# A change to a kernel

A Trainium2 kernel in raw Bass. Each change is traced through the code before it is run; then its result is given, and at the end why.

## The inputs

From the reference program:

~~~python
D_MODEL = 1024
BATCH = 1
SEQ = 256
DEPTH = 2
HEAD_DIM = 64
N_SB = 6
N_DSA = 6
N_IDX = 8
IDX_DIM = 64
TOPK_MAX = 256
N_HG = 4
HG_DK = 128
HG_DV = 64
D_FF = 4 * D_MODEL
ROPE_THETA = 500000.0
ROT_DIM = HEAD_DIM // 4
Q_BLOCK = 128
HG_CHUNK = 64
EPS = 1e-6
F_MIN = 1e-12
NEG = -1e30
W_SB = N_SB * HEAD_DIM
W_DSA = N_DSA * HEAD_DIM
W_HF = N_HG * HG_DK
W_HV = N_HG * HG_DV
IDX_SCALE = (IDX_DIM * N_IDX) ** -0.5
SPLITS = (W_SB, W_SB, W_SB,
          W_DSA, HEAD_DIM, HEAD_DIM,
          N_IDX * IDX_DIM, IDX_DIM, N_IDX,
          W_HF, W_HF, W_HV, W_HV,
          D_MODEL, D_MODEL, D_MODEL)
D_IN = sum(SPLITS)
DEPTH_2 = 1
MEM_LEN = 256
GRID_W = 64
NA_HEADS = D_MODEL // (2 * HEAD_DIM)
NA_WIN_ROWS = 8
NA_WIN_COLS = 16
DIL_PAIRS = ((128, 1), (512, 4), (2048, 16))
DIL_GROUPS = len(DIL_PAIRS)
DIL_HEADS_PER_GROUP = D_MODEL // (4 * HEAD_DIM)
DIL_HEADS = DIL_GROUPS * DIL_HEADS_PER_GROUP
DIL_BLOCK = 128
MEM_HEADS = 4
T5_BUCKETS = 32
T5_MAX_DIST = 1024
def setup_inputs(seed=0):
    out = dict(first_inputs(seed))
    for name, value in second_inputs(seed + 1).items():
        if name != "x":
            out[name + "_2"] = value
    return out
def setup_inputs(seed=0):
    import zlib
    import numpy as np
    out = dict(_drawn_inputs(seed))
    spreads = {}
    factors = {'norm_mix': 3.234,
     'qn_dsa': 5.829,
     'kn_dsa': 6.961,
     'hgrn_lb': 3.562,
     'hgrn_onorm': 4.469,
     'g_mix_2': 8.0,
     'qk_gain_2': 4.251,
     't5_table_2': 4.041,
     'g_mem_2': 8.0,
     'b_r1_2': 64.0,
     'b_r2_2': 34.768,
     'na_rpb_2': 4.558,
     'g_ffn_2': 8.0}
    for name, (base, spread) in spreads.items():
        noise = np.random.default_rng([zlib.crc32(name.encode()), seed]).standard_normal(out[name].shape)
        drawn = base * np.exp(spread * noise) if base else spread * noise
        out[name] = jnp.asarray(drawn.astype(out[name].dtype))
    for name, factor in factors.items():
        out[name] = (out[name] * factor).astype(out[name].dtype)
    return out
~~~

## The kernel

This version passes the check below. Parts that the changes do not touch are left out, as marked.

~~~python
import math
from contextlib import ExitStack
import numpy as np
import concourse.bass as bass
from concourse import mybir
F32 = mybir.dt.float32
U32 = mybir.dt.uint32
ALU = mybir.AluOpType
ACT = mybir.ActivationFunctionType
AX = mybir.AxisListType
P = 128
T = 256
NT = T // P
D = 1024
KD = D // P
# ... lines 16 to 37 left out
GRID = 64
N_EXP, N_GRP, EPG = 32, 4, 8
# ... lines 40 to 43 left out
QUADS = N_EXP // 4
# ... lines 45 to 61 left out
def chunks_of_layer(l):
# ... lines 63 to 69 left out
    return [((l, key), 0 if key == "kv" else l, name, r0, 8, c0, w) for key, name, r0, c0, w in c]
def chunks_of_block2():
    c = [(("p", j), "w_in_2", 0, 512 * j, 512) for j in P_ORDER]
    c += [(("wo", j), "w_out_2", 0, 512 * j, 512) for j in range(2)]
    return [((2, key), 0, name, r0, 8, c0, w) for key, name, r0, c0, w in c]
# ... lines 75 to 151 left out
class Banks:
# ... lines 153 to 157 left out
    def give(self, key, long=False, told=True):
# ... lines 159 to 164 left out
        self.give_at(key, b, told)
    def give_at(self, key, b, told=True):
        assert key not in self.at, key
        self.at[key] = (b, self.uses[b], self.fulls[b] if told else None)
        self.uses[b] += 1
        self.fulls[b] += told
    def bank(self, key):
        return self.at[key][0]
    def full(self, key):
        b, _, f = self.at[key]
        return self.full_sem[b], f + 1
    def freed(self, key):
        b, u, _ = self.at[key]
        return self.free_sem[b], u + 1
# ... lines 179 to 181 left out
def build(nc, a, out):
    ctx = ExitStack()
    with ctx:
        ctx.enter_context(nc.allow_non_contiguous_dma(reason="parameter columns of a few KiB"))
        def sb(name, shape, dt=F32):
            return ctx.enter_context(nc.sbuf_tensor(name, shape, dt))
        def sem(name):
            return ctx.enter_context(nc.semaphore(name))
# ... lines 190 to 339 left out
        X = Cutter(region, REGION)
        ffn_squares = X.cut(NT, D)
        xg, yslot = X.cut(KD, P), X.cut(D)
        quad_hid, aTq = X.cut(512), X.cut(4, P)
        gateT = yslot[:, 512:768]
# ... lines 345 to 349 left out
        put = Cutter(region, at_put + 72 + 48 + 192, at_put).cut(T)
# ... lines 351 to 357 left out
                      hT_flat.rearrange("p (e f) -> p e f", e=2)]
        wslot += [None, own_slot[:, :, :]]
        S = Cutter(region, at_six + 4096 + P, at_six)
        aT = [S.cut(4, T) for _ in range(2)]
        gate = [S.cut(T) for _ in range(2)]
        sgm = [S.cut(T) for _ in range(2)]
        hm = [S.cut(T) for _ in range(4)]
        zeros = S.cut(P)
        overflow = sb("overflow", [1, 8], mybir.dt.int32)
        psum = [ctx.enter_context(nc.psum_tensor(f"bank{b}", [P, 512], F32)) for b in range(8)]
        NA_ROW = NA_HEADS * 15 * 31
        kv_dram = nc.dram_tensor("mem_kv_rows", [P, NT * 512], F32, kind="Internal").ap()
        na_dram = nc.dram_tensor("na_bias_rows", [GRID, NA_ROW], F32, kind="Internal").ap()
        t5_row_dram = nc.dram_tensor("t5_rows", [12, 512], F32, kind="Internal").ap()
        t5_dram = nc.dram_tensor("t5_bias_rows", [12, P, 512], F32, kind="Internal").ap()
        gate_dram = nc.dram_tensor("gate_rows", [N_EXP, T], F32, kind="Internal").ap()
        bank_full = [sem(f"bank{b}_full") for b in range(8)]
        bank_free = [sem(f"bank{b}_free") for b in range(8)]
        slot_full = [sem(f"slot{j}_full") for j in range(MSLOTS)]
        (x_late_loaded, first_half_loaded, down_chunk_used, consts_loaded, x_loaded, first_loaded, eps_set, act_step, dve_step, ss_ready, ffn_squared, ffn_summed,
         rs_ready, diag_ready, log1p_ready, exp_z_ready, sp_ready, sba_ready, head_sums, head_std, R_ready, sig_ready, f_ready,
         logf_ready, level_exponents, level_exps, level_ready, o_sums, o_std, og_ready, rel_used, rowmax_ready,
         exps_ready, probs_ready, probsT_used, gates_ready, mix_ready, hid_ready, lb_shifted, lb_exps,
# ... lines 381 to 387 stand in the diff
             "logf_ready level_exponents level_exps level_ready o_sums o_std og_ready rel_used rowmax_ready "
             "exps_ready probs_ready probsT_used gates_ready mix_ready hid_ready lb_shifted lb_exps "
             "mem_loaded kv_stored kv_loaded dense_turned dense_hT t5_loaded t5_masked t5_stored t5_copied bias_loaded seg_squared seg_sums seg_std seg_normed "
# ... lines 391 to 397 stand in the diff
        NCH = len(chunks)
        chunk_at = {c[0]: n for n, c in enumerate(chunks)}
        arrive, slot_total = [], [0] * MSLOTS
        for n, c in enumerate(chunks):
            slot_total[n % SLOTS] += 16 * {"w_br": 3, "w_down": 2}.get(c[2], 1)
            arrive.append((slot_full[n % SLOTS], slot_total[n % SLOTS]))
        exp_arrive = []
        for m in range(QUADS * QCH):
            j = EXP_SLOT[m % MSLOTS]
            slot_total[j] += 32 if j == HALVES else 16
            exp_arrive.append((slot_full[j], slot_total[j]))
        def slot(n):
            return ring[:, n % SLOTS, :, :]
        bk = Banks(bank_full, bank_free)
        last_use = [None] * NCH
        def used(chunk, key):
            last_use[chunk_at[chunk]] = bk.full(key)
        def give_turns(l, name, half):
            for j in (2 * half, 2 * half + 1):
                bk.give((l, name, j))
        for l in range(DEPTH):
            if l == 0:
                give_turns(l, "hT", 0)
# ... lines 421 to 433 left out
            for s in MIX:
# ... lines 435 to 453 left out
                elif s[0] == "u":
                    for h in (2 * s[1], 2 * s[1] + 1):
                        bk.give_at((l, "u", h), bk.bank((l, "z", h)))
# ... lines 457 to 486 left out
            for j, m in enumerate(PRODUCTS):
                bk.give_at((l, "down", m), RING if j == RING else (bk.turn + j) % RING)
# ... lines 489 to 513 left out
        for pair in PAIR_ORDER:
            for i in range(NT):
# ... lines 516 to 519 left out
                elif pair < 6:
                    c0 = P - P * i
                    segs = [(PTt(8 + 2 * g + pair - 4), PTt(14 + 2 * g + pair - 4),
                             heads_of(PPi, 3072 + 256 * g + P * (pair - 4))) for g in range(DIL_G)]
                    bias = [[dil_rows[:, 0:2, 2 * (pair - 4) + hh, c0:c0 + T], dil_rows[:, 2, 2 * (pair - 4) + hh, c0:c0 + T]]
# ... lines 525 to 534 left out
        for st in B2:
# ... lines 536 to 541 left out
            elif st[0] == "dl":
                if st[1] == DIL_UNITS:
                    bk.ring = 4
                    bk.turn = bk.bank((2, "p", P_ORDER[-1], 1)) + 1
# ... lines 546 to 553 left out
            elif st[0] == "w" and st[3] == WO_FIRST:
                _, n, i, _ = st
                if n == 0:
                    bk.give_at((2, "wo", 0, i), 4 + i)
# ... lines 558 to 563 left out
            used((2, ("wo", n)), (2, "wo", n, 1))
        for i in range(NT):
            bk.give((2, "router", i))
        give_turns(2, "h2T", 1)
        bk.give((2, "rank"))
        bk.give_at((2, "gateT"), 7)
        for r in range(4):
            bk.give_at((2, "y", r), 4 + r)
        exp_last, n_used = [], 0
        for q in range(QUADS):
            if q == 0:
                for n in range(2):
                    bk.give_at((2, "xg", 0, n), n)
            for j in range(2):
                bk.give_at((2, "up", q, j), 2 + j)
                for c in range(3):
                    n_used += 1
                    exp_last.append((expert_chunk_used, n_used))
                exp_last.append(bk.full((2, "up", q, j)))
                if j == 0:
                    bk.give_at((2, "put", q), 0)
            if q + 1 < QUADS:
                for n in range(2):
                    bk.give_at((2, "xg", q + 1, n), n)
# ... lines 588 to 593 stand in the diff
            exp_last.append(bk.full((2, "eo", q, 1)))
        ROUNDS = N_EXP // 2
        base2 = list(bk.uses)
        segments = [(mem_kv, 0, 4, 5, 1.0, 0), (PP, 1536, 12, 2, 0.125, 4), (PP, 2304, 12, 3, 1.0, 5),
                    (PP, 3840, 4, 4, 0.125, 7), (PP, 0, 8, 0, 0.125, 0), (PP, 512, 8, 1, 1.0, 1)]
        tiles2 = [(PP, 128 * c) for c in range(8)] + [(PP, 1536 + 128 * c) for c in range(12)] + \
                 [(PP, 3840), (PP, 3968), (kv, 0), (kv, 128)]
        x_there = [[[(x_loaded, 16)] * NT, [(x_late_loaded, 16)] * NT]] + \
            [[[bk.freed((l, w, n, i) if w == "wo" else (l, w, DOWN_THERE[n][i])) for i in range(NT)] for n in range(2)]
             for l, w in ((0, "wo"), (0, "down"), (1, "wo"), (1, "down"), (2, "wo"))]
        mem_there = [[(mem_loaded, 16)] * NT] * 2
        down_done = [[bk.freed((l, "down", m)) for m in PRODUCTS] for l in range(DEPTH)]
        norms = [(x, x_there[0], (0, "hT"), g_mix[:, 0, :], hR, junk_mix),
                 (mem_rows, mem_there, (2, "memT"), g_mem2, memT, junk_mix),
                 (x, x_there[1], (0, "h2T"), g_mlp[:, 0, :], hT, junk_mlp),
                 (x, x_there[2], (1, "hT"), g_mix[:, 1, :], hR, junk_mix),
                 (x, x_there[3], (1, "h2T"), g_mlp[:, 1, :], hT, junk_mlp),
                 (x, x_there[4], (2, "hT"), g_mix2, hT, xn2[:, 0, :]),
                 (x, x_there[5], (2, "h2T"), g_ffn2, hT, ffn_squares[:, 0, :])]
        N_MIX, N_MEM, N_MLP, N_P, N_FFN = (0, 3), 1, (2, 4), 5, 6
        ACT_TURNS = {n: (0, 1) if n in (N_MIX[1], N_P) else (0, 2) for n in range(N_FFN)}
        def hid_done(l, tile):
            return hid_ready, 16 * l + 2 * (tile // 4 + 1)
        def up_weights(l, c):
            w = slot(chunk_at[(l, ("up", c))])
            return [[w[:, 4 * kh:4 * kh + 4, 256 * fh:256 * fh + 256] for kh in range(2)] for fh in range(2)]
        def gate_weights(l, c):
            w = slot(chunk_at[(l, ("g", c))])
            return [[w[:, 4 * kh:4 * kh + 4, 256 * fh:256 * fh + 256] for kh in range(2)] for fh in range(2)]
        def gate_sums(l, c):
            own_, a21 = own_quarters, gate_weights(l, c)[1][0]
            if c == 4:
                return own_[:, 0], own_[:, 1], a21, own_[:, 2]
            return own_[:, 3], low_quarters[:, 0], a21, low_quarters[:, 1]
        def h_quarters():
            return [[hT[:, 4 * kh:4 * kh + 4, P * i:P * i + P] for i in range(NT)] for kh in range(2)]
        def down_weights(l, c4):
            v = slot(chunk_at[(l, ("down", c4))]).rearrange("p (h t n) f -> p h t n f", h=2, t=2)
            return [[v[:, h, :, n, :] for n in range(2)] for h in range(2)]
        def down_rows(c4):
            v = hid.rearrange("p (h f) (i t) -> p h f i t", h=2, i=NT)
            return [[v[:, h, 2 * c4:2 * c4 + 2, i, :] for h in range(2)] for i in range(NT)]
        def load_chunk(queue, m):
            q, c = m // QCH, m % QCH
            es = slice(4 * q, 4 * q + 4)
            j = EXP_SLOT[m % MSLOTS]
# ... lines 640 to 647 stand in the diff
            if c < 8:
                r0 = 256 * (c % 4)
                src = a["w1_2" if c < 4 else "w3_2"][0, es, r0:r0 + 256, :].rearrange("e (p k) n -> p e (k n)", p=P)
            else:
                r0 = P * (c - 8)
                src = a["w2_2"][0, es, r0:r0 + P, :].rearrange("e p n -> p e n")
            if j != HALVES:
                queue.dma_start(dst, src).then_inc(exp_arrive[m][0], 16)
            else:
                for h in range(2):
                    queue.dma_start(two_halves[h], src[:, 2 * h:2 * h + 2, :]).then_inc(exp_arrive[m][0], 16)
        def load_expert(queue, q, ex):
            src = a[("w1_2", "w3_2", "w2_2")[q % 3]][0, bass.ds(ex, 1), :, :].rearrange("e (k p) n -> p (e k) n", p=P)
            dst = wslot[q]
            if q % 3 == 2:
                dst = dst.rearrange("p k n -> p (k n)").rearrange("p (k n) -> p k n", k=4)
            queue.dma_start(dst, src).then_inc(slot_full[q], 16)
        def load_expert_chunks(queue):
            for m in range(QUADS * QCH):
                if m >= MSLOTS:
                    queue.wait_ge(*exp_last[m - MSLOTS])
                elif EXP_SLOT[m] in (8, 9):
                    queue.wait_ge(*bk.freed((2, "dl", DIL_UNITS - 1, 1, 1)))
# ... lines 671 to 673 left out
                elif EXP_SLOT[m] in (6, 7):
                    queue.wait_ge(*bk.freed((2, "dl", NA_UNITS - 1, 0, 1)))
                elif EXP_SLOT[m] == HALVES:
                    queue.wait_ge(ffn_squared, 2 * NT)
                    queue.wait_ge(*bk.freed((2, "router", NT - 1)))
                elif EXP_SLOT[m] < SLOTS:
                    queue.wait_ge(*last_use[NCH - SLOTS + (EXP_SLOT[m] - NCH) % SLOTS])
                else:
                    queue.wait_ge(*bk.freed((2, "pair", KD - 1)))
# ... lines 683 to 685 left out
        def _(sp):
# ... lines 687 to 693 left out
            for n, (_, l, name, r0, kt, c0, w) in enumerate(chunks):
# ... lines 695 to 703 left out
                if name == "w_br":
                    k = 0
                    for part, kk in (("w_br_sb", 3), ("w_br_dsa", 3), ("w_br_hgrn", 2)):
                        src = a[part][l, :, c0:c0 + w].rearrange("(k p) n -> p k n", p=P)
                        sp.dma_start(s[:, k:k + kk, 0:w], src).then_inc(arrive[n][0], 16)
                        k += kk
                elif name == "w_down":
                    for h in range(2):
                        rows = slice(D_FF // 2 * h + r0, D_FF // 2 * h + r0 + 2 * P)
                        sp.dma_start(s[:, 4 * h:4 * h + 4, :].rearrange("p (t n) f -> p t (n f)", t=2),
                                     a[name][l, rows, :].rearrange("(t p) n -> p t n", p=P)).then_inc(arrive[n][0], 16)
                else:
                    src = a[name][l, r0:r0 + kt * P, c0:c0 + w].rearrange("(k p) n -> p k n", p=P)
# ... lines 717 to 730 left out
            for r in range(4):
                i, n = r % 2, r // 2
                sp.wait_ge(*bk.freed((2, "y", 2 * i + n)))
                cs = slice(512 * n, 512 * n + 512)
                sp.dma_start(out.rearrange("b (i p) d -> p (b i) d", p=P)[:, i, cs], x_out[:, i, cs]
# ... lines 736 to 738 left out
        def _(pool):
# ... lines 740 to 743 left out
            rows, cols = 15, 31
# ... lines 745 to 760 left out
            for r in range(2):
                for h in range(NA_HEADS):
                    src = bass.AP(tensor=na_dram.tensor, offset=(h * rows + 5 - r) * cols + 15,
                                  ap=[[NA_ROW - 1, GRID], [cols, 6], [1, GRID]])
# ... lines 765 to 773 left out
        def _(pe):
            mm, turn = nc.tensor.matmul, nc.tensor.transpose
            def bank_of(key):
                if bk.at[key][1]:
                    pe.wait_ge(*bk.before(key))
                return psum[bk.bank(key)]
            def full(ins, key):
                ins.then_inc(bank_full[bk.bank(key)], 1)
# ... lines 782 to 785 left out
            def wait_freed(keys):
                last = {}
                for k in keys:
                    s, v = bk.freed(k)
                    last[bk.bank(k)] = max(v, last.get(bk.bank(k), 0))
                for b in sorted(last):
                    pe.wait_ge(bank_free[b], last[b])
            def turn_half(n, half):
# ... lines 794 to 796 left out
                for j in (2 * half, 2 * half + 1):
                    b = bank_of((l, name, j))
# ... lines 799 to 806 left out
            def feature_major(key, w, act, halves=(0, 1)):
                b = bank_of(key) if 0 in halves else psum[bk.bank(key)]
# ... lines 809 to 812 left out
            def token_major(key, w, act, i, halves=(0, 1)):
                b, cols = bank_of(key) if 0 in halves else psum[bk.bank(key)], w.shape[2]
                for k in range(4 * halves[0], 4 * halves[-1] + 4):
                    t = mm(b[:, 0:cols], act(k)[:, i * P:(i + 1) * P], w[:, k, :],
# ... lines 817 to 835 left out
            def attention(at, kind, u):
                segs, i, _ = at.duos[u]
                U = at.first + u
                if kind == "dl":
                    for part, (g0, g1) in enumerate(at.parts(u)):
                        b = [bank_of((at.tag, "dl", u, part, hh)) for hh in range(2)]
                        for g in range(g0, g1):
                            q, kk, _ = segs[g]
                            for hh in range(2):
                                r = slice(HD * hh, HD * hh + HD)
# ... lines 846 to 849 left out
                elif kind == "dt":
                    pe.wait_ge(probs_ready, U + 1)
                    p = at.prb(u)
                    for g in range(len(segs)):
                        b = bank_of((at.tag, "dt", u, g))
# ... lines 855 to 859 left out
                elif kind == "dp":
                    key = (at.tag, "pair", u // 2)
                    b = bank_of(key) if u % 2 == 0 else psum[bk.bank(key)]
                    wait_freed([(at.tag, "dt", u, g) for g in range(len(segs))])
                    last = NT * len(segs) - 1
                    for g, (_, _, v) in enumerate(segs):
                        for kt in range(NT):
                            n = NT * g + kt
                            for hh in range(2):
                                c = 2 * T * g + T * hh + P * kt
                                t = mm(b[HD * hh:HD * hh + HD, i * P:(i + 1) * P], v[hh][kt], at.prT[U % 2][:, c:c + P],
                                       start=(n == 0), stop=(n == last))
                    t.then_inc(probsT_used, 1)
            def gate_product(l, c, t2, m):
# ... lines 874 to 886 left out
                if m in GATE_STARTS:
                    bank_of((l, GATE_STARTS[m], c, t2))
                name, place = UP_PLACE[m]
                b = psum[bk.bank((l, {"ux": "gx", "uy": "gy"}[name], c, t2))][:, P * place:P * place + P]
# ... lines 891 to 895 left out
            for l in range(DEPTH):
# ... lines 897 to 899 left out
                for name, cols, _ in projections(l)[1:7 if l == 0 else 6]:
                    if name == "hi":
                        pe.wait_ge(consts_loaded, 32)
                        pe.wait_ge(diag_ready, l + 1)
                        b = bank_of((l, "rsb"))
# ... lines 905 to 913 left out
                    for i in range(NT):
                        token_major((l, name, i), w[:, :, 0:cols],
                                    raw_tile if name != "kv" else lambda k: memT[:, k, :], i)
                wait_freed([(l, "rsb")])
                for s in MIX:
# ... lines 919 to 925 left out
                    elif kind == "rt":
                        pe.wait_ge(R_ready, l + 1)
                        b, c = bank_of(key), s[1]
# ... lines 929 to 932 left out
                    elif kind in FM:
                        rows = [slice(HD * hh, HD * hh + HD) for hh in range(2)]
# ... lines 935 to 939 left out
                    elif kind == "t5":
                        if l == 0:
                            pe.wait_ge(t5_loaded, 48)
                            for g in range(DIL_G):
                                b = bank_of((2, "t5", g))
# ... lines 945 to 947 left out
                    elif kind == "z":
                        c = s[1]
                        wait_freed([(l, n, c) for n in ("sq", "sk")])
                        b = [bank_of((l, "z", 2 * c + hh)) for hh in range(2)]
                        for hh, r in enumerate(rows):
                            mm(b[hh][:, 0:T], skT[r, c, 0:P], sqT[r, c, :], start=True, stop=False)
                        for hh, r in enumerate(rows):
                            t = mm(b[hh][:, T:T + P], skT[r, c, P:T], sqT[r, c, P:T], start=False, stop=True)
                            full(t, (l, "z", 2 * c + hh))
                    elif kind == "u":
                        pe.wait_ge(sp_ready, l * 3 + s[1] + 1)
                        c = s[1]
                        b = [bank_of((l, "u", 2 * c + hh)) for hh in range(2)]
# ... lines 961 to 965 left out
                    elif kind == "o":
# ... lines 967 to 970 left out
                        b = bank_of(key)
# ... lines 972 to 979 left out
                    elif kind == "ix":
# ... lines 981 to 983 left out
                        r, b = slice(64 * (j % 2), 64 * (j % 2) + 64), bank_of(key)
                        t = mm(b[:, 0:T], RT[r, 4 + j // 2, i * P:(i + 1) * P], RT[r, 8, :], start=True, stop=True)
                        full(t, key)
                    elif kind == "hx":
                        pe.wait_ge(level_ready, l * 8 + 1)
                        b = bank_of(key)
# ... lines 990 to 992 left out
                    elif kind == "hl":
# ... lines 994 to 996 left out
                        b = bank_of(key)
# ... lines 998 to 1004 left out
                    elif kind == "ho":
                        wait_freed([(l, "hi", 0), (l, "hi", 1), (l, "hx"), (l, "hl", 8, 0), (l, "hl", 8, 1)])
                        b = bank_of(key)
# ... lines 1008 to 1014 left out
                    elif kind == "oht":
                        pe.wait_ge(og_ready, l + 1)
                        b = bank_of(key)
# ... lines 1018 to 1026 left out
                for m in range(KD):
                    w = arrived((l, ("br", m // 4)))[:, :, P * (m % 4):P * (m % 4) + P]
                    b = bank_of((l, "yab", m))
# ... lines 1030 to 1034 left out
                    b = bank_of((l, "yh", m))
# ... lines 1036 to 1049 left out
                def up_product(c, t2, m):
# ... lines 1051 to 1055 left out
                    b = psum[bk.bank((l, name, c, t2))][:, P * place:P * place + P]
# ... lines 1057 to 1061 left out
                for t2 in range(2):
                    bank_of((l, "uy", 0, t2))
                    up_product(0, t2, "m1")
                turn_half(N_MLP[l], 1)
                pe.wait_ge(up_sums_ready, 8 * l + 1)
                pe.wait_ge(h_sums_ready, 4 * l + 1)
# ... lines 1068 to 1070 left out
                for t2 in range(2):
                    bank_of((l, "ux", 0, t2))
                    up_product(0, t2, "m2")
                    up_product(0, t2, "m3")
                pe.wait_ge(h_sums_ready, 4 * l + 4)
# ... lines 1076 to 1078 left out
                for c in range(1, 8):
                    arrived((l, ("up", c)))
                    pe.wait_ge(up_sums_ready, 8 * l + c + 1)
                    for t2 in range(2):
                        bank_of((l, "uy", c, t2))
                        bank_of((l, "ux", c, t2))
                        for m in UP_ORDER:
                            up_product(c, t2, m)
                for c4 in range(8):
                    arrived((l, ("down", c4)))
                    pe.wait_ge(*hid_done(l, 17 + 2 * c4))
                    pe.wait_ge(sums_ready, 8 * l + c4 + 1)
# ... lines 1091 to 1095 left out
                    for m in PRODUCTS:
                        key, (left, right) = (l, "down", m), factors[m]
                        b = bank_of(key) if c4 == 0 else psum[bk.bank(key)]
# ... lines 1099 to 1108 left out
            for st in B2:
# ... lines 1110 to 1114 left out
                elif kind == "pt":
# ... lines 1116 to 1119 left out
                    b = bank_of((2, "pt", c2))
# ... lines 1121 to 1137 left out
                elif kind == "w":
# ... lines 1139 to 1142 left out
                    b = bank_of(key) if k == WO_FIRST else psum[bk.bank(key)]
# ... lines 1144 to 1152 left out
            def spin(b, n):
                for _ in range(n):
                    mm(psum[b][:, :], ident, oT2_rows, start=True, stop=True)
# ... lines 1156 to 1165 left out
            b, chosen = bank_of((2, "rank")), fine[4]
# ... lines 1167 to 1175 left out
            def turn_tables():
                pe.wait_ge(gates_made, 1)
                b = bank_of((2, "gateT"))
# ... lines 1179 to 1181 left out
            def turn_puts(q):
                pe.wait_ge(put0_ready, q + 1)
                b = bank_of((2, "put", q))
                for i in range(NT):
                    t = turn(b[:, P * i:P * i + P], pick[:, i, :], ident)
                full(t, (2, "put", q))
            def gather_rows(q, n, tiles):
                key = (2, "xg", q, n)
                b = bank_of(key) if tiles[0] == 0 else psum[bk.bank(key)]
                for k in tiles:
                    for i in range(NT):
                        t = mm(b[:, P * k:P * k + P], x_rows[:, i, 2 * n + k // 2, k % 2, :],
                               pick[:, i, :], start=(i == 0), stop=(i == NT - 1))
                if tiles[-1] == 3:
                    full(t, key)
            def gather(q):
                pe.wait_ge(pick_ready, q + 1)
                gather_rows(q, 0, (0, 1, 2, 3))
                gather_rows(q, 1, (0, 1, 2, 3) if q else (0, 1))
            def expert_chunk(m):
                pe.wait_ge(*exp_arrive[m])
                j = EXP_SLOT[m % MSLOTS]
                if j == HALVES:
# ... lines 1205 to 1219 stand in the diff
                    b = bank_of((2, "up", q, j))
                    for c in range(4):
                        if q == 0 and j == 0 and c == 1:
                            gather_rows(0, 1, (2, 3))
                        if j == 0 and c % 2 == 0:
                            wait_freed([(2, "xg", q, c // 2)])
                        if q == QUADS - 1 and j == 1 and c:
                            for _ in range(3):
                                mm(psum[1][:, :], ident, x[:, 0, 0:512], start=True, stop=True)
                        w = expert_chunk(QCH * q + 4 * j + c)
                        for k in range(2):
                            for e in range(4):
                                t = mm(b[32 * e:32 * e + 32, :], xg[:, 2 * c + k, 32 * e:32 * e + 32], w[e][:, 512 * k:512 * k + 512],
                                       start=(c == 0 and k == 0), stop=(c == 3 and k == 1))
                        if c < 3:
                            t.then_inc(expert_chunk_used, 1)
                    full(t, (2, "up", q, j))
                    if j == 0:
                        turn_puts(q)
                        if q == 0:
                            turn_tables()
                if q + 1 < QUADS:
                    gather(q + 1)
                b = bank_of((2, "turn", q))
                pe.wait_ge(*bk.freed((2, "up", q, 1)))
                for k in range(4):
                    t = turn(b[:, P * k:P * k + P], quad_hid[:, P * k:P * k + P], ident)
                full(t, (2, "turn", q))
                outs = [bank_of((2, "eo", q, n)) for n in range(2)]
                wait_freed([(2, "turn", q)])
                for c in range(4):
                    if q == QUADS - 1 and c in (1, 2):
                        for _ in range(3):
                            mm(psum[1][:, :], ident, x[:, 0, 0:512], start=True, stop=True)
                    w = expert_chunk(QCH * q + 8 + c)
# ... lines 1255 to 1260 stand in the diff
                        if c == 3:
                            full(t, (2, "eo", q, n))
# ... lines 1263 to 1270 stand in the diff
                wait_freed([(2, "y", q) for q in range(4)])
                for j in range(4):
                    for k in (2 * j, 2 * j + 1):
                        for i in range(NT):
                            c = T * (k % 2) + P * i
                            t = turn(psum[j][:, c:c + P], x[:, i, k * P:(k + 1) * P], ident)
                    t.then_inc(dense_turned, 1)
                pe.wait_ge(dense_hT, 4)
                for q in range(4):
                    i, n = q // 2, q % 2
                    t = mm(psum[4 + q][:, :], ident, x_out[:, i, 512 * n:512 * n + 512], start=True, stop=False)
                    if q >= 2:
                        t.then_inc(dense_step, 1)
                with pe.Fori(0, ROUNDS) as it:
                    for e in range(2):
                        for j in range(2):
                            q = 3 * e + j
                            pe.wait_ge(slot_full[q], it * 16 + (slot_total[q] + 16))
                        for m in range(4):
                            pe.wait_ge(bank_free[m], it * 2 + (base2[m] + e))
                            for j in range(2):
                                for k in range(KD):
                                    t = mm(psum[m][:, T * j:T * j + T], wslot[3 * e + j][:, k, P * m:P * m + P],
# ... lines 1294 to 1298 left out
                        for k in range(4):
                            pe.wait_ge(aT_ready, it * 8 + (4 * e + k + 1))
                            for r in range(4):
                                i, n = r // 2, r % 2
                                t = mm(psum[4 + r][:, :], aT[e][:, k, i * P:(i + 1) * P],
# ... lines 1304 to 1306 left out
                for q in range(4):
                    i, n = q // 2, q % 2
                    t = mm(psum[4 + q][:, :], zeros, x_out[:, i, 512 * n:512 * n + 512], start=False, stop=True)
                t.then_inc(dense_step, 1)
        @block.scalar
        def _(act):
# ... lines 1313 to 1318 left out
            def read(key):
                act.wait_ge(*bk.full(key))
                return psum[bk.bank(key)]
            def free(ins, key):
                ins.then_inc(bank_free[bk.bank(key)], 1)
# ... lines 1324 to 1341 left out
            def seg_square(j):
                buf, col, nh, g, sc, c = segments[j]
                w = nh * HD
                for i in range(NT):
                    keys = [(0, "kv", i)] if j == 0 else \
                        [(2, "p", cc, i) for cc in range(col // 512, (col + w - 1) // 512 + 1)]
                    for k in keys:
                        act.wait_ge(*bk.freed(k))
# ... lines 1350 to 1358 left out
            def attention(at, kind, u):
                segs, i, _ = at.duos[u]
                U, w = at.first + u, T * len(at.duos[u][0])
                if kind == "dl":
                    if len(at.parts(u)) > 1:
                        act.wait_ge(rowmax_ready, at.in_parts(u))
                    for hh in range(2):
                        if len(at.parts(u)) == 1:
                            act.wait_ge(*bk.freed((at.tag, "dl", u, 0, hh)))
# ... lines 1368 to 1377 left out
                elif kind == "dp" and u % 2 == 1:
                    act.wait_ge(probsT_used, U + 1)
                    key = (at.tag, "pair", u // 2)
                    free(A_(at.pair_out(u // 2), psum[bk.bank(key)][:, 0:T], ACT.Copy), key)
            act.wait_ge(eps_set, 1)
            for l in range(DEPTH):
# ... lines 1384 to 1418 left out
                for s in MIX:
# ... lines 1420 to 1426 left out
                    elif kind == "gf":
                        c, t2 = s[1:]
                        act.wait_ge(*bk.freed((l, "gy", c, t2)))
# ... lines 1430 to 1432 left out
                    elif kind == "gs":
                        n = 24 - LATE_GATES
                        for m in range(n):
                            act.wait_ge(*bk.freed((l, "g", m)))
# ... lines 1437 to 1439 left out
                    elif kind == "hq":
                        m = s[1]
                        act.wait_ge(*bk.freed((l, "hg", m) if m < 2 else (l, "hq", m - 2)))
# ... lines 1443 to 1462 left out
                    elif kind == "u":
                        two = sbL[:, 2 * s[1]:2 * s[1] + 2, :]
                        for h in (2 * s[1], 2 * s[1] + 1):
                            act.wait_ge(*bk.freed((l, "u", h)))
# ... lines 1467 to 1491 left out
                for n in range(16):
                    c, t2 = n // 2, n % 2
                    A_(corners[t2][:, 6, :], read((l, "uy", c, t2))[:, 0:P], ACT.Copy).then_inc(m1_copied, 1)
                    act.wait_ge(*bk.freed((l, "uy", c, t2)))
# ... lines 1496 to 1524 left out
            for half in range(2):
                for i in range(NT):
# ... lines 1527 to 1530 left out
                    cs = slice(512 * half, 512 * half + 512)
                    A_(ffn_squares[:, i, cs], src[:, i, cs], ACT.Square, accum_out=ss_ffn[:, i, half:half + 1]
# ... lines 1533 to 1543 left out
            for q in range(QUADS):
                A_(quad_hid, read((2, "up", q, 0))[:, :], ACT.Sigmoid).then_inc(experts_up, 1)
                key = (2, "put", q)
                free(A_(put, read(key)[:, 0:T], ACT.Copy), key)
                key = (2, "turn", q)
                free(A_(aTq, read(key)[:, :].rearrange("p (k s) -> p k s", k=4), ACT.Copy), key)
                key = (2, "eo", q, 0)
                free(A_(yslot[:, 0:512], read(key)[:, :], ACT.Copy), key)
            act.wait_ge(overflow_known, 1)
            more = act.value_load(overflow[0:1, 0:1], min_val=0, max_val=1)
            with act.If(more > 0):
                for j in range(4):
                    act.wait_ge(dense_turned, j + 1)
                    for k in (2 * j, 2 * j + 1):
                        t = A_(hT[:, k, :], psum[j][:, T * (k % 2):T * (k % 2) + T], ACT.Copy, scale=g_ffn2[:, k:k + 1])
                    t.then_inc(dense_hT, 1)
                with act.Fori(0, ROUNDS) as it:
                    for e in range(2):
                        for m in range(4):
# ... lines 1563 to 1567 left out
                            A_(sgm[m % 2], psum[m][:, 0:T], ACT.Sigmoid).then_inc(sig2_ready, 1)
        @block.vector
        def _(dve):
# ... lines 1571 to 1576 left out
            def read(key):
                dve.wait_ge(*bk.full(key))
                return psum[bk.bank(key)]
            def free(ins, key):
                ins.then_inc(bank_free[bk.bank(key)], 1)
            def own(key):
                dve.wait_ge(*bk.freed(key))
# ... lines 1584 to 1630 left out
            def attention(at, kind, u):
# ... lines 1632 to 1634 left out
                if kind == "dl":
# ... lines 1636 to 1647 left out
                    for part, (g0, g1) in enumerate(parts):
# ... lines 1649 to 1685 left out
            def up_weight_sums(l, c):
# ... lines 1687 to 1692 left out
                V.tensor_tensor(s4, a12, s2, ALU.subtract).then_inc(up_sums_ready, 1)
            def up_row_sums(l, half):
# ... lines 1695 to 1698 left out
                if half == 0:
                    V.tensor_tensor(t1, b12, b11, ALU.subtract).then_inc(h_sums_ready, 1)
                else:
                    dve.wait_ge(h_sums_ready, 4 * l + 1)
                    V.tensor_tensor(t2, b22, t1, ALU.subtract).then_inc(h_sums_ready, 1)
                    V.tensor_tensor(t3, b22, b12, ALU.subtract).then_inc(h_sums_ready, 1)
                    dve.wait_ge(h_sums_ready, 4 * l + 2)
                    V.tensor_tensor(t4, t2, b21, ALU.subtract).then_inc(h_sums_ready, 1)
            def up_corners(l, c, t2):
# ... lines 1708 to 1713 left out
                dve.wait_ge(m1_copied, 16 * l + 2 * c + t2 + 1)
# ... lines 1715 to 1749 left out
            def down_sums(l, c4):
# ... lines 1751 to 1766 left out
                V.tensor_tensor(asum[:, 4], a12, a22, ALU.subtract).then_inc(sums_ready, 1)
            for l in range(DEPTH):
# ... lines 1769 to 1771 left out
                for n in ("d", "iq", "ik"):
                    for i in range(NT):
                        dve.wait_ge(*bk.freed((l, n, i)))
# ... lines 1775 to 1804 left out
                rsb = psum[bk.bank((l, "rsb"))][:, 0:T].unsqueeze(1)
# ... lines 1806 to 1817 left out
                for s in MIX:
# ... lines 1819 to 1824 left out
                    elif kind == "t5" and l == 0:
                        for g in range(DIL_G):
                            key, cs = (2, "t5", g), slice(512 * g, 512 * g + 512)
                            free(V.tensor_tensor(t5_rows[:, cs], read(key)[0:4, :], t5_rows[:, cs], ALU.add), key)
                            own(key)
                            V.tensor_copy(t5_rows[:, cs], t5_rows[:, cs]).then_inc(t5_masked, 1)
# ... lines 1831 to 1844 left out
                    elif kind == "hp":
                        for m in range(N_HG):
                            dve.wait_ge(*bk.freed((l, "hf", m)))
# ... lines 1848 to 1860 left out
                    elif kind == "ix":
                        i, j = s[1], s[2]
                        n = l * 16 + 8 * i + j
                        dve.wait_ge(*bk.freed(key))
# ... lines 1865 to 1938 left out
                    elif kind == "ho":
                        dve.wait_ge(*bk.freed(key))
# ... lines 1941 to 1974 left out
                V.tensor_scalar(neg_rs, rs[:, N_MLP[l], :], -1.0, None, ALU.mult).then_inc(neg_rs_ready, 1)
# ... lines 1976 to 1984 left out
                dve.wait_ge(neg_rs_ready, l + 1)
# ... lines 1986 to 2070 left out
            def picks_of_quad(q):
                if q:
                    dve.wait_ge(*bk.full((2, "put", q - 1)))
# ... lines 2074 to 2101 left out
            free(V.tensor_scalar(overflow[0:1, 0:1], one[10][0:1, 0, :], float(CAP), None, ALU.is_gt), (2, "rank"))
            own((2, "rank"))
            V.tensor_copy(overflow[0:1, 1:2], overflow[0:1, 0:1]).then_inc(overflow_known, 1)
            V.scalar_tensor_tensor(out=fine[2], in0=fine[0], scalar=float(CAP), in1=fine[5], op0=ALU.is_gt,
                                   op1=ALU.mult).then_inc(gates_made, 1)
            rows_of_quad(0)
            puts_of_quad(0)
            for q in range(QUADS):
                dve.wait_ge(experts_up, q + 1)
                key = (2, "up", q, 0)
                free(V.tensor_tensor(quad_hid, psum[bk.bank(key)][:, :], quad_hid, ALU.mult), key)
                own(key)
                if q == 0:
                    t = V.tensor_copy(gateT[0:N_EXP, :], read((2, "gateT"))[0:N_EXP, 0:T])
                    free(t, (2, "gateT"))
                    own((2, "gateT"))
                    V.tensor_copy(gateT[N_EXP:N_EXP + 1, 0:8], gateT[0:1, 0:8]).then_inc(gateT_ready, 1)
                if q + 1 < QUADS:
                    picks_of_quad(q + 1)
                key = (2, "up", q, 1)
                free(V.tensor_tensor(quad_hid, read(key)[:, :], quad_hid, ALU.mult), key)
                if q + 1 < QUADS:
                    rows_of_quad(q + 1)
                    puts_of_quad(q + 1)
# ... lines 2126 to 2132 stand in the diff
                dve.wait_ge(sums_done, r + 1)
                free(V.scalar_tensor_tensor(out=x_out[:, i, 512 * n:512 * n + 512], in0=xs, scalar=sd[:, N_FFN, i:i + 1],
                                            in1=psum[bk.bank(key)][:, :], op0=ALU.mult, op1=ALU.add), key)
            dve.wait_ge(overflow_known, 1)
            more = dve.value_load(overflow[0:1, 0:1], min_val=0, max_val=1)
            with dve.If(more > 0):
                V.memset(zeros, 0.0).then_inc(zeros_set, 1)
                with dve.Fori(0, ROUNDS) as it:
                    for e in range(2):
                        dve.wait_ge(gate_row[e], it * 16 + 16)
                        dve.wait_ge(dense_step, it * 2 + (e + 1))
                        for m in range(4):
                            g = 4 * e + m
                            a_, b_ = psum[m][:, 0:T], psum[m][:, T:2 * T]
                            dve.wait_ge(sig2_ready, it * 8 + (g + 1))
                            V.tensor_tensor(hm[2 * (m % 2)], a_, sgm[m % 2], ALU.mult).then_inc(dve_step, 1)
                            dve.wait_ge(dve_step, it * 8 + (steps[0] + g + 1))
                            V.tensor_tensor(hm[2 * (m % 2) + 1], b_, hm[2 * (m % 2)], ALU.mult
                                            ).then_inc(bank_free[m], 1)
                            dve.wait_ge(bank_free[m], it * 2 + (base2[m] + e + 1))
                            V.tensor_tensor(aT[e][:, m, :], hm[2 * (m % 2) + 1], gate[e], ALU.mult
                                            ).then_inc(aT_ready, 1)
                dve.wait_ge(dense_step, N_EXP + 3)
                for q in range(4):
                    i, n = q // 2, q % 2
                    V.tensor_copy(x_out[:, i, 512 * n:512 * n + 512], psum[4 + q][:, :]).then_inc(dense_rows, 1)
# ... lines 2159 to 2170 left out
def host_constants(v):
# ... lines 2172 to 2174 left out
    cols, live = host_parameters(v)
    cols += [-(p >= j).astype(f), -np.ones((P, P), f)]
    sbmask = np.concatenate([past, np.ones((P, P), f), past], axis=1)
    cols += [(sbmask - 1) * f(1e30)]
    t = np.arange(T)[None, :]
    cols += [(t <= p + P * i).astype(f) for i in range(NT)]
    for lev in range(1, 8):
        h = HG_CHUNK >> (lev - 1)
        cols.append(((p // (2 * h) == j // (2 * h)) & (p % (2 * h) < h) & (j % (2 * h) >= h)).astype(f))
    cols.append(np.eye(P, dtype=f))
    cols.append(np.broadcast_to((t % HG_CHUNK != 0).astype(f), (P, T)))
    inv = f(500000.0) ** (-(np.arange(8, dtype=f) * f(2.0)) / f(16))
    ang = np.arange(T, dtype=f)[:, None] * inv[None, :].astype(f)
    for fn in (np.cos, np.sin):
        cols += [fn(ang[i * P:(i + 1) * P]).astype(f) for i in range(NT)]
    c, k = (np.arange(P) % GRID)[:, None], np.arange(GRID)[None, :]
    c0 = np.clip(c - 8, 0, GRID - 16)
    cols.append(np.where((k >= c0) & (k < c0 + 16), 0, NEG).astype(f))
    cols += [np.eye(P, dtype=f)] + live + [sbmask]
    cols.append(np.broadcast_to((N_EXP - np.arange(N_EXP)).astype(f), (P, N_EXP)))
    cols.append(np.broadcast_to((1 + np.arange(CAP)).astype(f), (P, CAP)))
    main = np.ascontiguousarray(np.concatenate(cols, axis=1))
# ... lines 2197 to 2201 left out
    for g, (win, dil) in enumerate(DIL):
# ... lines 2203 to 2221 left out
~~~

## The check

Each version is built for the chip and then run in the instruction-level simulator with its race detector on. The run must end, and the outputs must be finite and agree with the reference within bounds. A version can fail by a data race, a semaphore race, a deadlock, NaN or inf, wrong values, a read of memory that it has not written, or a refusal by the build. The simulator fills memory that was never written with NaN and refuses most reads of bytes that still belong to an earlier tile.

## Change 1, to the kernel above

~~~diff
--- before.py
+++ after.py
@@ -381,7 +381,7 @@
          mem_loaded, kv_stored, kv_loaded, dense_turned, dense_hT, t5_loaded, t5_masked, t5_stored, t5_copied, bias_loaded, seg_squared, seg_sums, seg_std, seg_normed,
          router_shifted, router_exps, gates_made, gateT_ready, gate_stored, aT_ready, sig2_ready,
          dense_rows, out_stored, na_stored, zeros_set, picks_made, pick_ready, put0_ready, h_rows_ready, overflow_known, experts_up, dense_step, expert_chunk_used, sums_done,
-         sums_ready, neg_rs_ready, up_sums_ready, h_sums_ready, m1_copied, last_half_loaded,
+         sums_ready, neg_rs_ready, up_sums_ready, h_sums_ready, m1_copied, last_half_loaded, last_quarter_loaded,
          gate_sums_ready, gate_rows_ready, gate_m1_copied, late_gates_ready) = [sem(n) for n in (
              "x_late_loaded first_half_loaded down_chunk_used consts_loaded x_loaded first_loaded eps_set act_step dve_step ss_ready ffn_squared ffn_summed "
              "rs_ready diag_ready log1p_ready exp_z_ready sp_ready sba_ready head_sums head_std R_ready sig_ready f_ready "
@@ -391,7 +391,7 @@
              "router_shifted router_exps gates_made gateT_ready gate_stored aT_ready sig2_ready "
              "dense_rows out_stored na_stored zeros_set "
              "picks_made pick_ready put0_ready h_rows_ready overflow_known experts_up dense_step expert_chunk_used sums_done "
-             "sums_ready neg_rs_ready up_sums_ready h_sums_ready m1_copied last_half_loaded "
+             "sums_ready neg_rs_ready up_sums_ready h_sums_ready m1_copied last_half_loaded last_quarter_loaded "
              "gate_sums_ready gate_rows_ready gate_m1_copied late_gates_ready").split()]
         gate_row = [sem(f"gate_row{j}") for j in range(2)]
         chunks = chunks_of_layer(0) + chunks_of_layer(1) + chunks_of_block2()
@@ -588,6 +588,8 @@
             bk.give_at((2, "turn", q), 2)
             for n in range(2):
                 bk.give_at((2, "eo", q, n), 3 - n)
+            if q == QUADS - 1:
+                bk.give_at((2, "eo", q, 2), 2)
             for c in range(3):
                 n_used += 1
                 exp_last.append((expert_chunk_used, n_used))
@@ -640,8 +642,8 @@
             if j != HALVES:
                 dst = wslot[j].rearrange("p k n -> p (k n)").rearrange("p (e f) -> p e f", e=4)
             if m == QUADS * QCH - 1:
-                for n, loaded in ((0, exp_arrive[m][0]), (1, last_half_loaded)):
-                    cs = slice(512 * n, 512 * n + 512)
+                for c0, c1, loaded in ((0, 512, exp_arrive[m][0]), (512, 768, last_half_loaded), (768, 1024, last_quarter_loaded)):
+                    cs = slice(c0, c1)
                     queue.dma_start(dst[:, :, cs], a["w2_2"][0, es, P * (c - 8):P * (c - 7), cs].rearrange("e p n -> p e n")
                                     ).then_inc(loaded, 16)
                 return
@@ -1205,15 +1207,22 @@
                     return [two_halves[e // 2][:, e % 2, :] for e in range(4)]
                 four = wslot[j].rearrange("p k n -> p (k n)").rearrange("p (e f) -> p e f", e=4)
                 return [four[:, e, :] for e in range(4)]
-            def scatter(q, n):
-                pe.wait_ge(*bk.freed((2, "eo", q, n)))
+            def scatter(q, n, quarter=None):
+                pe.wait_ge(*bk.freed((2, "eo", q, 2 if quarter == 1 else n)))
+                cs = slice(0, 512) if quarter is None else slice(256 * quarter, 256 * quarter + 256)
                 for i in range(NT):
                     key = (2, "y", 2 * i + n)
                     b = bank_of(key) if q == 0 else psum[bk.bank(key)]
-                    t = mm(b[:, :], put[:, P * i:P * i + P], yslot[:, 512 * n:512 * n + 512],
+                    t = mm(b[:, cs], put[:, P * i:P * i + P], yslot[:, 512 * n + cs.start:512 * n + cs.stop],
                            start=(q == 0), stop=(q == QUADS - 1))
-                    if q == QUADS - 1:
+                    if q == QUADS - 1 and quarter != 0:
                         t.then_inc(sums_done, 1)
+            def last_products(w, c0, c1):
+                b = psum[bk.bank((2, "eo", QUADS - 1, 1))]
+                for e in range(4):
+                    t = mm(b[32 * e:32 * e + 32, c0:c1], aTq[:, 3, 32 * e:32 * e + 32], w[e][:, 512 + c0:512 + c1],
+                           start=False, stop=True)
+                return t
             gather(0)
             for q in range(QUADS):
                 for j in range(2):
@@ -1255,6 +1264,8 @@
                     for n in range(2):
                         if n and c == 3 and q == QUADS - 1:
                             pe.wait_ge(last_half_loaded, 16)
+                            full(last_products(w, 0, 256), (2, "eo", q, 1))
+                            break
                         for e in range(4):
                             t = mm(outs[n][32 * e:32 * e + 32, :], aTq[:, c, 32 * e:32 * e + 32],
                                    w[e][:, 512 * n:512 * n + 512], start=(c == 0), stop=(c == 3))
@@ -1263,8 +1274,13 @@
                     if c < 3:
                         t.then_inc(expert_chunk_used, 1)
                 wait_freed([(2, "put", q)])
-                for n in range(2):
-                    scatter(q, n)
+                scatter(q, 0)
+                if q < QUADS - 1:
+                    scatter(q, 1)
+            pe.wait_ge(last_quarter_loaded, 16)
+            full(last_products(w, 256, 512), (2, "eo", QUADS - 1, 2))
+            for quarter in range(2):
+                scatter(QUADS - 1, 1, quarter)
             pe.wait_ge(overflow_known, 1)
             more = pe.value_load(overflow[0:1, 0:1], min_val=0, max_val=1)
             with pe.If(more > 0):
@@ -2126,7 +2142,12 @@
                 if q == 0:
                     dve.wait_ge(gate_stored, 16)
                 key = (2, "eo", q, 1)
-                free(V.tensor_copy(yslot[:, 512:1024], read(key)[:, :]), key)
+                if q < QUADS - 1:
+                    free(V.tensor_copy(yslot[:, 512:1024], read(key)[:, :]), key)
+                else:
+                    free(V.tensor_copy(yslot[:, 512:768], read(key)[:, 0:256]), key)
+                    key = (2, "eo", q, 2)
+                    free(V.tensor_copy(yslot[:, 768:1024], read(key)[:, 256:512]), key)
             for r in range(4):
                 i, n = r % 2, r // 2
                 key, xs = (2, "y", 2 * i + n), x[:, i, 512 * n:512 * n + 512]
~~~

### Trace

1. The hunks in order.
- Two hunks add the semaphore `last_quarter_loaded` to the tuple and the name string.
- The give hunk adds key `(2,"eo",7,2)` on bank 2 for the last quad (QUADS = 32/4 = 8).
- `load_chunk` splits the last chunk's second DMA into columns 512:768 and 768:1024, each with its own semaphore.
- `scatter` gains `quarter`, and `last_products` is new. It writes a 256-column part of bank 2.
- In the c == 3 loop of q = 7, n = 1 becomes `last_products(w, 0, 256)` and a `break`.
- The tail of the loop runs `scatter(q, 0)`, then `scatter(q, 1)` for q < 7. After the loop come the second quarter product and two quarter scatters.
- The vector hunk splits the last `yslot[:, 512:1024]` copy in two, with a free for each.

2. Names. The new semaphore sits after `last_half_loaded` in both lists, so unpacking matches. The total semaphore count cannot be formed from the printed lines, and growth is one.

3. Loading. The triples are (0,512) on `exp_arrive[m][0]`, (512,768) on `last_half_loaded` and (768,1024) on `last_quarter_loaded`. Each column is written once, 256 or 512 floats per run, and source and destination are cut by the same `cs`. The tensor engine waits `exp_arrive` inside `expert_chunk`, then `last_half_loaded` at 16 before reading `w[e][:, 512:768]`, then `last_quarter_loaded` at 16 before reading 768:1024. Each new semaphore has exactly one DMA of 16, and the Trainium skill's DMA page says the full 16 means all data landed. Closed.

4. Does `break` leave something unsignalled? At q = 7, c = 3, n = 0 the four products run and `full(t, (2,"eo",7,0))` fires on bank 3. At n = 1 the wait and `full(last_products(w,0,256), (2,"eo",7,1))` fire on bank 2. The `break` ends only the n loop. The following `if c < 3` does not apply. `w` still holds the c = 3 views after the q loop, so `last_products(w,256,512)` reads the right chunk. Closed.

5. Counts on bank 2. Let uses be u and fulls f when `(2,"eo",7,1)` is given. That key waits full f+1 and is freed at u+1. Key `(2,"eo",7,2)` then has full f+2 and freed u+2. The tensor engine increments `bank_full[2]` once for each key, and the vector engine increments `bank_free[2]` once for each. `base2 = list(bk.uses)` is taken afterwards, so the dense branch includes the extra use. For these two keys the increments of each semaphore come from one engine in order. No count disagreement.

6. Accumulation flags. Bank 2 gets start=True at c = 0 over columns 0:512 in each 32-partition quadrant, start=False at c = 1, 2. The two quarter products use start=False, so 0:256 and 256:512 each add their c = 3 term to the partial sums. For e = 0..3 the rows are 32e:32e+32 and the left operand is `aTq[:, 3, 32e:32e+32]`, matching the old product. Values are right if nothing else disturbs the bank.

7. Scatter. Quarter 0 has `cs` 0:256 and reads `yslot` 512:768; quarter 1 has 256:512 and reads 768:1024. Waits are freed of `eo 1` for quarter 0 and of `eo 2` for quarter 1. `yslot` 512:768 is written by the vector copy that frees `eo 1`, and 768:1024 by the one that frees `eo 2`. Reads follow writes. Overwriting `yslot` while scatter(6,1) still reads it is excluded, since `full` of `eo 1` at q = 7 comes from a later matmul and matmuls complete in program order.

8. `sums_done`: scatter(7,0) gives 1 (y0) and 2 (y2). Quarter 0 gives none. Quarter 1 gives 3 (y1) and 4 (y3). The vector loop r = 0..3 reads y0, y2, y1, y3 at values 1, 2, 3, 4. At value 3 the tensor engine writes y3 in bank 7 while the vector engine reads bank 5: different banks. Closed.

9. Deadlock? Vector: `eo 1` copy, then `eo 2` copy, then the y loop. Tensor: full `eo 1`, put and `eo 0` freed by the scalar engine, full `eo 2`, then the freed waits. The vector `eo 2` copy needs only `full`, which waits on no vector result of this part. No cycle.

10. Who keeps the second quarter product off bank 2 while the vector engine reads it? The bank is `psum[bk.bank((2,"eo",7,1))]`, bank 2. After `full(..., (2,"eo",7,1))` the vector engine may start `V.tensor_copy(yslot[:, 512:768], read(key)[:, 0:256])`, a read of bank 2 on all 128 partitions. The tensor engine goes on: `wait_freed([(2,"put",7)])` is bank 0, freed by the scalar engine. `scatter(7,0)` waits `freed((2,"eo",7,0))`, bank 3, freed by the scalar copy into `yslot[:, 0:512]`. Then comes `pe.wait_ge(last_quarter_loaded, 16)`, a DMA count. Then `last_products(w, 256, 512)` writes bank 2, columns 256:512, all four quadrants.

11. Is any of those waits behind the vector read? The put copy precedes the expert products. The scalar `eo 0` copy waits `full` of `eo 0` only. The quarter DMA is issued after the queue's slot wait, with no link to the `eo 1` copy. The wait on `freed((2,"eo",7,1))` stands only in `scatter(7,1,0)`, after the write. `bank_of` on the new key would have waited for the earlier use, but is never called for it. So nothing orders the read and the write.

12. Do disjoint columns help? The Trainium skill's PSUM page says a TensorE write and a VectorE read in the same bank and quadrant collide even at disjoint columns; it asks for guarding by bank × quadrant. Before the change one `full` covered the whole bank after its last product, so no write followed the read unordered. Here the vector read and the tensor write are separated only by two scatter matmuls and a DMA wait that may already be met.

13. Bank 3's reader is ordered before the tensor engine touches it again, and banks 5 and 7 receive quarter writes before either `sums_done` value is reached. The `psum[1]` filler products are untouched.

14. Weighing: loading, counts, flags and scatter order close. The remaining fault is the unordered pair on bank 2 at the last quad, present on every schedule as a missing order. The bytes are disjoint, but it is a bank conflict all the same. The forecast is a race report on PSUM bank 2, vector read against tensor write.

Verdict before the run: it fails with a data race (chance of passing: 14 in 100).

### Result

The version failed with a data race.

~~~text
PsumBankConflict: PSUM bank conflict (core 0): PE WRITE(bank2) and the earlier DVE READ(bank2) both use PSUM bank 2, partitions 0-31, and nothing orders them: the earlier instruction is DVE instruction #1295 and engine PE is only synchronized with DVE instructions through #1294.
Prior Instruction I-10104 : DVE TensorCopy wait:S[bank2_full]>=110 out=[dt.float32@region_set+3584:[[31474, 128], [1, 256]]] in=[dt.float32@bank2_set:[[512, 128], [1, 256]]]  update:S[bank2_free]++1
Current Instruction I-6047 :  PE Matmult wait:S[last_quarter_loaded]>=16 out=[dt.float32@bank2_set+256:[[512, 32], [1, 256]]] in=[dt.float32@ring_set+8960:[[16384, 128], [1, 256]], dt.float32@region_set+4992:[[31474, 128], [1, 32]]] start_tensor_calc=False stop_tensor_calc=True tile_size=(128, 32) tile_position=(0, 0) 
~~~

## Trying a fix

Steps 10 and 11 found it. DVE #1295, waiting `bank2_full` >= 110, reads columns 0:256; I-6047, waiting only `last_quarter_loaded` >= 16, writes from 256. PE knows DVE through #1294. The write must wait until `(2, "eo", 7, 1)` is freed.

~~~diff
--- before.py
+++ after.py
@@ -1279,4 +1279,5 @@
                     scatter(q, 1)
             pe.wait_ge(last_quarter_loaded, 16)
+            pe.wait_ge(*bk.freed((2, "eo", QUADS - 1, 1)))
             full(last_products(w, 256, 512), (2, "eo", QUADS - 1, 2))
             for quarter in range(2):
~~~

The wait reaches u+1 only when the vector copy of columns 0:256 completes, so all four later products follow that read. The copy needs only the first `full`, so no cycle arises; the second copy's increment to u+2 follows the wait. Counts and space stay unchanged. The split load and both quarter copies remain. The remaining risk is a second fault in the quarter scatters or left-out lines, which looks small. Chance of passing: 92 in 100.

The patched version stopped with an error in the simulator.

~~~text
RuntimeError: I-6048: start=False matmul into bank2 outside an open accumulation group in that PSUM bank (none started, already stopped, or the data belongs to another group): missing start=True?
~~~

### A second try, on top of the first

The bank conflict is gone; a fault that it hid now shows. `last_products(w, 0, 256)` passes `stop=True`, closing each quadrant's group on bank 2. `last_products(w, 256, 512)` then writes there with `start=False`, so I-6048 is likely its first product. The quarter split set this off. `scatter` slips alike: quarter 0 stops the groups on banks 5 and 7 before quarter 1. There, only quarter 1 must stop, since nothing reads between. On bank 2 a read falls between, so the last quarter needs its own group. Bank 0 is free after `(2, "put", 7)`: its columns 256:512 can take all four chunks, started at c = 0 and stopped at c = 3. The added wait becomes needless. Delaying the first stop would leave the vector read inside an open group.

~~~diff
--- before.py
+++ after.py
@@ -590,5 +590,5 @@
                 bk.give_at((2, "eo", q, n), 3 - n)
             if q == QUADS - 1:
-                bk.give_at((2, "eo", q, 2), 2)
+                bk.give_at((2, "eo", q, 2), 0)
             for c in range(3):
                 n_used += 1
@@ -1215,9 +1215,9 @@
                     b = bank_of(key) if q == 0 else psum[bk.bank(key)]
                     t = mm(b[:, cs], put[:, P * i:P * i + P], yslot[:, 512 * n + cs.start:512 * n + cs.stop],
-                           start=(q == 0), stop=(q == QUADS - 1))
+                           start=(q == 0), stop=(q == QUADS - 1 and quarter != 0))
                     if q == QUADS - 1 and quarter != 0:
                         t.then_inc(sums_done, 1)
             def last_products(w, c0, c1):
-                b = psum[bk.bank((2, "eo", QUADS - 1, 1))]
+                b = psum[bk.bank((2, "eo", QUADS - 1, 2 if c0 else 1))]
                 for e in range(4):
                     t = mm(b[32 * e:32 * e + 32, c0:c1], aTq[:, 3, 32 * e:32 * e + 32], w[e][:, 512 + c0:512 + c1],
@@ -1255,5 +1255,5 @@
                     t = turn(b[:, P * k:P * k + P], quad_hid[:, P * k:P * k + P], ident)
                 full(t, (2, "turn", q))
-                outs = [bank_of((2, "eo", q, n)) for n in range(2)]
+                outs = [bank_of((2, "eo", q, n)) for n in range(3 if q == QUADS - 1 else 2)]
                 wait_freed([(2, "turn", q)])
                 for c in range(4):
@@ -1267,7 +1267,11 @@
                             full(last_products(w, 0, 256), (2, "eo", q, 1))
                             break
-                        for e in range(4):
-                            t = mm(outs[n][32 * e:32 * e + 32, :], aTq[:, c, 32 * e:32 * e + 32],
-                                   w[e][:, 512 * n:512 * n + 512], start=(c == 0), stop=(c == 3))
+                        parts = [(outs[n], 0, 512)]
+                        if n and q == QUADS - 1:
+                            parts = [(outs[1], 0, 256), (outs[2], 256, 512)]
+                        for part, c0, c1 in parts:
+                            for e in range(4):
+                                t = mm(part[32 * e:32 * e + 32, c0:c1], aTq[:, c, 32 * e:32 * e + 32],
+                                       w[e][:, 512 * n + c0:512 * n + c1], start=(c == 0), stop=(c == 3))
                         if c == 3:
                             full(t, (2, "eo", q, n))
@@ -1279,5 +1283,4 @@
                     scatter(q, 1)
             pe.wait_ge(last_quarter_loaded, 16)
-            pe.wait_ge(*bk.freed((2, "eo", QUADS - 1, 1)))
             full(last_products(w, 256, 512), (2, "eo", QUADS - 1, 2))
             for quarter in range(2):
~~~

Bank 2 now closes at columns 0:256 and, outside the dense branch, is only read afterwards. Bank 0 keeps one group per quadrant until its own stop, and banks 5 and 7 stop once. `bank_of` waits for the put copy, which precedes the turn copy on the scalar engine, so no cycle arises. Counts follow the bank keys, and `base2` is read later. The remaining risk is a left-out use of bank 0, or how the simulator judges the quarter writes into groups started over 512 columns. Chance of passing: 88 in 100.

The patched version passed the check.

The run confirms that the check accepts the version with `eo 2` on bank 0 and the later stop on banks 5 and 7; it was not run on a chip. The patch cures the conflict and drops the first try's wait, keeping the split load and both copies. It gives up twelve wide products, now twenty-four narrower ones. No run tested the `scatter` stop alone, or a read inside an open group.

## Why change 1 failed

The rule for the first fault comes from the Trainium skill's PSUM page: two engines on one bank and quadrant need an order. Before the change, the one `full` for the second half followed its last product, and the next tensor write to that bank lay behind the vector engine's free.

The second fault has another rule. In the simulator, a product with `start=False`, written without `skip_group_check` as these are, needs an open accumulation group in its bank. `stop=True` ends the group for columns still to be written too, so without `skip_group_check` a last term split by columns may stop only in its last part, or each part needs its own group.

A chip could be harmed by the first fault: by that page, overlapping accesses raise `PSUM_COLLISION` and the read can return wrong data. The second is a rule of the check: by the same page, `last_mm` has no observable effect on hardware. That page also says that hardware allows a synchronised read of a partial sum inside a group. Not run on a chip.

The trace in hindsight. The forecast was right. Steps 10 and 11 decided it, and step 12 supplies the rule.

Step 12 is false in "separated only by two scatter matmuls and a DMA wait": waits on `freed` of `put` and of `eo 0` stand there too, as step 10 lists; neither orders the vector read.

Step 13 is false in "before either `sums_done` value is reached": bank 7's second quarter is written after value 3 and before value 4. That is harmless, since y3 is read at 4.

Step 6 follows the `start` flags and leaves out `stop=True` on the first quarter product, so step 14 is false in "flags" close and in "The remaining fault is the unordered pair". The run of the first try showed the second fault. The patched version passed with the loading of step 3 and the `sums_done` order of step 8 unchanged; the bank 2 counts of step 5 no longer apply to `eo 2`.

To carry over. When a product in one PSUM bank is split so that part of it is signalled full early, check that the late part waits for the reader or lies in another bank or quadrant, since disjoint columns of one bank and quadrant do not protect it; check also that the early part does not stop the accumulation group that the late part still adds to.
